# A change to a kernel

A Trainium2 kernel in Tile for eight cores. Each change is traced through the code before it is run; then its result is given, and at the end why.

## The inputs

From the reference program:

~~~python
D_MODEL = 1024
BATCH = 1
SEQ = 512
DEPTH = 2
GRID_W = 64
CTX_LEN = 256
FOUR_GROUPS = 4
FOUR_GROUP_W = D_MODEL // 16
FOUR_WIDTH = FOUR_GROUPS * FOUR_GROUP_W
RET_HEADS = 4
RET_HEAD_DIM = (3 * D_MODEL // 8) // 4
RET_WIDTH = RET_HEADS * RET_HEAD_DIM
NA_HEADS = 6
NA_HEAD_DIM = (3 * D_MODEL // 8) // 6
NA_WIDTH = NA_HEADS * NA_HEAD_DIM
PROJ_WIDTH = FOUR_WIDTH + 4 * RET_WIDTH + 3 * NA_WIDTH
SPLIT_IDX = (FOUR_WIDTH,
             FOUR_WIDTH + RET_WIDTH,
             FOUR_WIDTH + 2 * RET_WIDTH,
             FOUR_WIDTH + 3 * RET_WIDTH,
             FOUR_WIDTH + 4 * RET_WIDTH,
             FOUR_WIDTH + 4 * RET_WIDTH + NA_WIDTH,
             FOUR_WIDTH + 4 * RET_WIDTH + 2 * NA_WIDTH)
RET_CHUNK = 128
NA_WIN_ROWS = 8
NA_WIN_COLS = 16
NA_QBLOCK_COLS = 16
NA_KBLOCK_COLS = NA_QBLOCK_COLS + NA_WIN_COLS
D_FF = ((8 * D_MODEL // 3 + 255) // 256) * 256
ROPE_BASE = 10000.0
NORM_EPS = 1e-6
NEG_INF = -1e30
_drawn_inputs = setup_float32
def setup_float32(seed: int = 0) -> dict:
    key = jax.random.key(0)
    ks = jax.random.split(key, 20)
    nrm = lambda k, shape, s: jax.random.normal(k, shape, jnp.float32) * s
    gamma0 = 1.0 - 2.0 ** (-5.0 - np.arange(RET_HEADS))
    logit0 = jnp.asarray(np.log(gamma0 / (1.0 - gamma0)).astype(np.float32))
    return {
        "x": nrm(ks[0], (BATCH, SEQ, D_MODEL), 1.0),
        "c": nrm(ks[1], (BATCH, D_MODEL), 1.0),
        "ctx": nrm(ks[2], (BATCH, CTX_LEN, D_MODEL), 1.0),
        "c_ctx": nrm(ks[3], (D_MODEL,), 1.0),
        "w_ada": nrm(ks[4], (DEPTH, D_MODEL, 6 * D_MODEL), 0.5 * D_MODEL ** -0.5),
        "b_ada": nrm(ks[5], (DEPTH, 6 * D_MODEL), 0.01),
        "g_mix": 1.0 + nrm(ks[6], (DEPTH, D_MODEL), 0.05),
        "w_in": nrm(ks[7], (DEPTH, D_MODEL, PROJ_WIDTH), D_MODEL ** -0.5),
        "ret_decay_logit": logit0[None, None, :] + nrm(ks[8], (DEPTH, 2, RET_HEADS), 0.1),
        "ret_norm_g": 1.0 + nrm(ks[9], (DEPTH, RET_WIDTH), 0.05),
        "w_four": nrm(ks[10], (DEPTH, FOUR_WIDTH, FOUR_WIDTH), FOUR_WIDTH ** -0.5),
        "na_rpb": nrm(ks[11], (DEPTH, NA_HEADS, 2 * NA_WIN_ROWS - 1, 2 * NA_WIN_COLS - 1), 0.1),
        "w_out": nrm(ks[12], (DEPTH, D_MODEL, D_MODEL), D_MODEL ** -0.5),
        "g_ffn": 1.0 + nrm(ks[13], (DEPTH, D_MODEL), 0.05),
        "w1": nrm(ks[14], (DEPTH, D_MODEL, D_FF), D_MODEL ** -0.5),
        "w3": nrm(ks[15], (DEPTH, D_MODEL, D_FF), D_MODEL ** -0.5),
        "w2": nrm(ks[16], (DEPTH, D_FF, D_MODEL), D_FF ** -0.5),
        "g_final": 1.0 + nrm(ks[17], (D_MODEL,), 0.05),
    }
def setup_float32(seed=0):
    import zlib
    import numpy as np
    out = dict(_drawn_inputs(seed))
    spreads = {}
    factors = {'b_ada': 3.607, 'g_mix': 2.967, 'ret_norm_g': 6.584, 'na_rpb': 8.0, 'g_ffn': 6.245}
    for name, (base, spread) in spreads.items():
        noise = np.random.default_rng([zlib.crc32(name.encode()), seed]).standard_normal(out[name].shape)
        drawn = base * np.exp(spread * noise) if base else spread * noise
        out[name] = jnp.asarray(drawn.astype(out[name].dtype))
    for name, factor in factors.items():
        out[name] = (out[name] * factor).astype(out[name].dtype)
    return out
def setup_inputs():
    return {k: jnp.asarray(v).astype(jnp.bfloat16) for k, v in setup_float32(0).items()}
~~~

## The kernel

This version passes the check below.

~~~python
import numpy as np
import ml_dtypes
import concourse.bass as bass
from concourse import mybir
from concourse.expressions import s_assert_within, smax, smin
BF = mybir.dt.bfloat16
F32 = mybir.dt.float32
I32 = mybir.dt.int32
ACT = mybir.ActivationFunctionType
ALU = mybir.AluOpType
AX = mybir.AxisListType
G8 = [list(range(8))]
D = 1024
NEG = -1e30
EPS = 1e-6
KS = 96 ** -0.5
def input_shard_spec():
    c8 = ("core_a", "core_b", "hbm")
    return {
        "x": (None, None, c8),
        "ctx": (None, None, c8),
        "w_out": (None, None, c8),
        "w1": (None, None, c8),
        "w3": (None, None, c8),
        "w2": (None, c8, None),
        "g_mix": (None, c8),
        "g_ffn": (None, c8),
        "g_final": (c8,),
    }
def _tables():
    bf = ml_dtypes.bfloat16
    p = np.arange(128)
    ident = np.eye(128)
    tok = np.arange(512)
    nat = (tok % 8) * 64 + tok // 8
    row, col = nat // 64, nat % 64
    inv = 10000.0 ** (-np.arange(24) / 24.0)
    ar, ac = inv[:, None] * row[None], inv[:, None] * col[None]
    cos = np.zeros((128, 512)); sin = np.zeros((128, 512))
    cos[:96] = np.concatenate([np.cos(ar), np.cos(ar), np.cos(ac), np.cos(ac)])
    sin[:96] = np.concatenate([np.sin(ar), np.sin(ar), np.sin(ac), np.sin(ac)])
    perm = np.zeros((128, 128))
    for b in (0, 48):
        for i in range(24):
            perm[b + 24 + i, b + i] = -1.0
            perm[b + i, b + 24 + i] = 1.0
    w = np.arange(64)
    aw = 2 * np.pi * np.outer(w, w) / 64
    cw = np.zeros((128, 128))
    cw[:64, :64] = np.cos(aw); cw[:64, 64:] = -np.sin(aw)
    masks = []
    for j, c0 in ((0, 0), (1, 8), (3, 32)):
        cq = 16 * j + p // 8
        ws = np.clip(cq - 8, 0, 48)
        kc = c0 + np.arange(256) // 8
        masks.append((kc[None] >= ws[:, None]) & (kc[None] < ws[:, None] + 16))
    cb = np.concatenate([ident, perm, cw, cos, sin] + [np.where(m, 0.0, NEG) for m in masks], 1).astype(bf)
    nj = np.stack([nat[kb * 128 + p] for kb in range(4)], 1)
    lj = np.stack([p, p + 128], 1)
    m2 = np.stack([p < 64, p >= 64], 1)
    cf = np.concatenate([ident, nj, lj, m2], 1).astype(np.float32)
    def dft(n, pos):
        a = 2 * np.pi * ((pos[:, None] * pos[None]) % n) / n
        t = np.stack([np.cos(a), np.sin(a)], 1) / np.sqrt(n * 64.0)
        return np.ascontiguousarray(t.reshape(n // 128, 128, 2, n).transpose(1, 0, 2, 3)).astype(bf)
    return cb, cf, dft(512, nat), dft(256, np.arange(256))
def kernel(tc, ins, outs):
    nc = tc.nc
    pid = nc.partition_id()
    from contextlib import ExitStack
    es = ExitStack()
    with es:
        const = es.enter_context(tc.sbuf_pool(name="const", bufs=1))
        wp = es.enter_context(tc.sbuf_pool(name="wp", bufs=1))
        wk = es.enter_context(tc.sbuf_pool(name="wk", bufs=2))
        big = es.enter_context(tc.sbuf_pool(name="big", bufs=1))
        rxp = es.enter_context(tc.sbuf_pool(name="rxp", bufs=3))
        ps = es.enter_context(tc.psum_pool(name="ps", bufs=1))
        _body(tc, nc, ins, outs, pid, const, wp, wk, big, rxp, ps)
def _body(tc, nc, ins, outs, pid, const, wp, wk, big, rxp, ps):
    V, S, P, T = nc.vector, nc.scalar, nc.gpsimd, nc.tensor
    b4 = pid % 4
    isb = pid // 4
    bb = smax(pid, 4) - 4
    hs = bb + bb // 2
    qoff = smin(pid, 4) * 96 + isb * 1152 + hs * 64 + 256
    goff = smin(pid, 4) * 96 + bb * 64 + 1408 - isb * 1792
    qoff = s_assert_within(qoff, 256, 2048)[0]
    goff = s_assert_within(goff, 0, 1696)[0]
    hs = s_assert_within(hs, 0, 4)[0]
    cbn, cfn, dln, dcn = _tables()
    cb = const.tile([128, cbn.shape[1]], BF, name="cb")
    cf = const.tile([128, cfn.shape[1]], F32, name="cf")
    tdl = const.tile([128, 4, 2, 512], BF, name="tdl")
    tdc = const.tile([128, 2, 2, 256], BF, name="tdc")
    ident, perm, cw = cb[:, 0:128], cb[:, 128:256], cb[:, 256:384]
    cosT, sinT = cb[:, 384:896], cb[:, 896:1408]
    msk = lambda v: cb[:, 1408 + 256 * v:1664 + 256 * v]
    identf = cf[:, 0:128]
    nj = lambda kb: cf[:, 128 + kb:129 + kb]
    lj = lambda lb: cf[:, 132 + lb:133 + lb]
    hm = lambda h: cf[:, 134 + h:135 + h]
    onesb = const.tile([128, 128], BF, name="onesb")
    onesf = const.tile([128, 128], F32, name="onesf")
    V.memset(onesb[:], 1.0)
    V.memset(onesf[:], 1.0)
    prow = const.tile([14, 128], BF, name="prow")
    prow2 = const.tile([5, 128], BF, name="prow2")
    P.memset(prow2[:], 0.0)
    ld = nc.sync.dma_start
    la = nc.scalar.dma_start
    cbd = nc.inline_tensor(cbn, name="tab_cb")
    nc_cf = nc.inline_tensor(cfn, name="tab_cf")
    cv = const.tile([128, 2, 8], BF, name="cv")
    la(out=cv[:, 0, :], in_=ins["c"][0].rearrange("(p k) -> p k", k=8))
    la(out=cv[:, 1, :], in_=ins["c_ctx"][:].rearrange("(p k) -> p k", k=8))
    la(out=prow[0:12, :], in_=ins["b_ada"][:, :].rearrange("l (j n) -> (l j) n", j=6)[:, bass.ds(pid * 128, 128)])
    la(out=prow[12:14, :], in_=ins["g_mix"][:, :])
    wada = [wp.tile([128, 8, 6, 128], BF, name=f"wada{l}", tag="wada") for l in range(2)]
    def load_ada(l, j0, j1):
        src = ins["w_ada"][l].rearrange("(p k) (j n) -> p k j n", k=8, j=6)
        return [ld(out=wada[l][:, :, j, :], in_=src[:, :, j, bass.ds(pid * 128, 128)]) for j in range(j0, j1)]
    load_ada(0, 0, 2)
    xin = const.tile([128, 6, 128], BF, name="xin")
    ld(out=xin[:, 0:2, :], in_=ins["ctx"][0].rearrange("(t p) f -> p t f", p=128))
    ld(out=xin[:, 2:6, :], in_=ins["x"][0].rearrange("(t p) f -> p t f", p=128))
    csil = const.tile([128, 8, 2], BF, name="csil")
    cth = const.tile([128, 2, 8], F32, name="cth")
    S.activation(cth[:], cv[:], ACT.Tanh, scale=0.5)
    V.tensor_scalar(cth[:], cth[:], 0.5, 0.5, ALU.mult, ALU.add)
    V.tensor_tensor(csil[:], cth[:].rearrange("p v k -> p k v"), cv[:].rearrange("p v k -> p k v"), ALU.mult)
    la(out=cb[:, 0:128], in_=cbd[:, 0:128])
    la(out=cf[:, 128:], in_=nc_cf[:, 128:])
    dk = const.tile([128, 4], BF, name="dk")
    ld(out=dk[:].rearrange("p (l d) -> p l d", l=2),
       in_=ins["ret_decay_logit"][:, :, bass.ds(b4, 1)].rearrange("l d o -> o l d").broadcast_to([128, 2, 2]))
    ld(out=cf[:, 0:128], in_=nc_cf[:, 0:128])
    win = [wp.tile([128, 8, 4, 128], BF, name=f"win{l}", tag="win") for l in range(2)]
    wo = [wp.tile([128, 8, 128], BF, name=f"wo{l}") for l in range(2)]
    woh = [wp.tile([128, 2, 128], BF, name=f"woh{l}") for l in range(2)]
    wtop = [wp.tile([128, 2, 128], BF, name=f"wtop{l}") for l in range(2)]
    wf = [wp.tile([128, 2, 256], BF, name=f"wf{l}") for l in range(2)]
    w1 = [wp.tile([128, 8, 352], BF, name=f"w1{l}", tag="w1") for l in range(2)]
    w3 = [wp.tile([128, 8, 352], BF, name=f"w3{l}", tag="w3") for l in range(2)]
    w2 = [wp.tile([128, 3, 1024], BF, name=f"w2{l}", tag="w2") for l in range(2)]
    for l in range(2):
        P.memset(wo[l][64:128, 0:4, :], 0.0)
        P.memset(woh[l][:], 0.0)
    FULL, HALF = [0, 2, 3, 5], [1, 4]
    def load_win(l):
        v = ins["w_in"][l].rearrange("(k p) c -> p k c", p=128)
        r = [ld(out=win[l][:, :, j, :], in_=v[:, :, bass.ds(qoff + 384 * j, 128)]) for j in range(3)]
        return r + [ld(out=win[l][:, :, 3, :], in_=v[:, :, bass.ds(goff, 128)])]
    def load_wo(l):
        w = ins["w_out"][l]
        r = [ld(out=wo[l][0:96, 0:4, :], in_=w[256:640, :].rearrange("(h p) c -> p h c", p=96))]
        for i in range(4):
            r.append(ld(out=wo[l][0:64, 4 + i, :], in_=w[640 + 64 * FULL[i]:704 + 64 * FULL[i], :]))
        for i in range(2):
            r.append(ld(out=woh[l][0:64, i, :], in_=w[640 + 64 * HALF[i]:704 + 64 * HALF[i], :]))
        r.append(ld(out=wtop[l][:], in_=w[0:256, :].rearrange("(t p) c -> p t c", p=128)))
        r.append(ld(out=wf[l][:], in_=ins["w_four"][l].rearrange("(t p) c -> p t c", p=128)))
        return r
    erow = const.tile([128, 2, 2, 288], BF, name="erow")
    zer = const.tile([128, 288], BF, name="zer")
    P.memset(zer[:], 0.0)
    rown = nc.dram_tensor("rpbown", [2, 2, 15, 32], BF)
    rscr = [nc.dram_tensor(f"rpbscr{i}", [128, 288], BF) for i in range(4)]
    def rpb_spread():
        for i in range(4):
            ld(out=bass.AP(rscr[i], 1, [[2305, 16], [288, 8], [1, 256]]),
               in_=bass.AP(rown, i * 480 + 7 * 32, [[0, 16], [-32, 8], [1, 256]]))
    def rpb_fetch():
        for i in range(4):
            ld(out=erow[:, i // 2, i % 2, :], in_=rscr[i][:, :])
    load_win(0)
    ld(out=prow2[0:2, :], in_=ins["g_ffn"][:, :])
    ld(out=prow2[2:3, :], in_=ins["g_final"][:].unsqueeze(0))
    ld(out=prow2[3:5, 0:96], in_=ins["ret_norm_g"][:, bass.ds(b4 * 96, 96)])
    ld(out=rown[:, :, :, 31:32], in_=zer[0:60, 0:1])
    for l in range(2):
        ld(out=rown[l, :, :, 0:31], in_=ins["na_rpb"][l][bass.ds(hs, 2), :, :])
    for i in range(4):
        ld(out=rscr[i][:, :], in_=zer[:])
    rpb_spread()
    rpb_fetch()
    dep = mybir.DependencyInfo(mybir.DependencyClass.Sync, mybir.DependencyReason.DATA)
    def load_ffn(l, kk):
        v1, v3 = [ins[n][l].rearrange("(k p) c -> p k c", p=128) for n in ("w1", "w3")]
        q = [ld(out=w1[l][:, k:k + kk, :], in_=v1[:, k:k + kk, :]) for k in range(0, 8, kk)]
        q += [ld(out=w3[l][:, k:k + kk, :], in_=v3[:, k:k + kk, :]) for k in range(0, 8, kk)]
        q += [ld(out=w2[l][:, t, :], in_=ins["w2"][l][t * 128:(t + 1) * 128, :]) for t in range(2)]
        return q + [ld(out=w2[l][0:96, 2, :], in_=ins["w2"][l][256:352, :])]
    def pace(q, gate, n):
        for i, x in enumerate(q):
            tc.add_manual_dep(x.ins, (gate if i < n else q[i - n]).ins.name, dep, reason="pace")
    def late_loads(gate):
        q = [ld(out=cb[:, 128:], in_=cbd[:, 128:])]
        q.append(ld(out=tdc[:], in_=nc.inline_tensor(dcn, name="tab_dc")[:, :, :, :]))
        q += load_wo(0)
        q.append(ld(out=tdl[:], in_=nc.inline_tensor(dln, name="tab_dl")[:, :, :, :]))
        q += load_ada(0, 2, 6)
        q += load_ffn(0, 8)
        pace(q, gate, len(q))
    def paced_loads(gate):
        q = []
        hk = [slice(0, 4), slice(4, 8)]
        va = ins["w_ada"][1].rearrange("(p k) (j n) -> p k j n", k=8, j=6)
        vi = ins["w_in"][1].rearrange("(k p) c -> p k c", p=128)
        def ada_(*js):
            for j in js:
                for k in hk:
                    q.append(ld(out=wada[1][:, k, j, :], in_=va[:, k, j, bass.ds(pid * 128, 128)]))
        ada_(0, 1, 4, 5)
        for j in range(4):
            for k in hk:
                q.append(ld(out=win[1][:, k, j, :], in_=vi[:, k, bass.ds(goff if j == 3 else qoff + 384 * j, 128)]))
        ada_(2, 3)
        q.extend(load_wo(1))
        pace(q, gate, 2)
    lnk = const.tile([128, 1], F32, name="lnk")
    P.memset(lnk[:], float(np.log(KS)))
    rowp = const.tile([128, 512], F32, name="rowp")
    delta = const.tile([128, 1280], F32, name="delta")
    P.iota(rowp[:], [[1, 64], [64, 8]], base=0, channel_multiplier=0, allow_small_or_imprecise_dtypes=True)
    P.iota(delta[:, 0:896], [[1, 112], [64, 8]], base=-48, channel_multiplier=0, allow_small_or_imprecise_dtypes=True)
    P.iota(delta[:, 896:1280], [[1, 384]], base=-128, channel_multiplier=-1, allow_small_or_imprecise_dtypes=True)
    P.tensor_scalar(delta[:, 0:896], delta[:, 0:896], nj(0), None, ALU.subtract)
    Bp = [big.tile([128, 2, 3, 256], BF, name=f"Bp{l}") for l in range(2)]
    junk = const.tile([128, 1], F32, name="junk")
    def table(f, src):
        S.activation(junk[:], src, f)
    def mm(name="mm"):
        return ps.tile([128, 512], F32, name="pmm", tag="mm", bufs=3)
    def po():
        return ps.tile([128, 512], F32, name="pso", tag="o", bufs=3)
    def pt(dt=F32):
        n = 512 if dt == F32 else 1024
        return ps.tile([128, n], dt, name="pst", tag="t", bufs=2)
    mhalf = const.tile([128, 2], F32, name="mhalf")
    P.memset(mhalf[:], -0.5)
    def rsqrt(out, in_):
        P.tensor_tensor(out, in_, mhalf[:], ALU.pow)
    def rsqrt_v(out, x):
        y, a, t, m = [wk.tile([128, 2], I32 if i == 0 else F32, name=f"rq{i}", bufs=3)[:] for i in range(4)]
        V.tensor_scalar(y, x.bitcast(I32), -0.5, 1597463007.0, ALU.mult, ALU.add)
        yf = y.bitcast(F32)
        V.tensor_tensor(a, yf, yf, ALU.mult)
        V.tensor_scalar(m, yf, 0.375, None, ALU.mult)
        V.tensor_tensor(t, a, x, ALU.mult)
        V.scalar_tensor_tensor(a, t, -10.0 / 3.0, t, ALU.add, ALU.mult)
        V.scalar_tensor_tensor(out, a, 5.0, m, ALU.add, ALU.mult)
    trig = []
    def exchange(*xs):
        with tc.collective(replica_groups=G8, shared_outs=[x[1] for x in xs], sems=len(xs)) as cc:
            inc = []
            for (kind, dst, src, _), r in zip(xs, cc.sems):
                kw = {"repeat": "R p f -> S p R f"} if kind == "g" else {"rearrange": "R p S f -> S p R f"}
                inc.append(cc.remote_dma_broadcast_einops(dst, src, remote_sem=r, **kw))
                trig.append(cc.last_trigger)
            for (kind, dst, src, _), r, i in zip(xs, cc.sems, inc):
                cc.wait_inc(r, i, acquire=[dst])
        return [x[3] for x in xs]
    pp = const.tile([128, 24], F32, name="pp")
    tp = pt(BF)
    T.transpose(tp[:, 0:14], prow[:], ident[0:14, 0:14])
    V.tensor_copy(pp[:, 0:12], tp[:, 0:12])
    V.tensor_scalar(pp[:, 12:14], tp[:, 12:14], 32.0, None, ALU.mult)
    ada = [const.tile([128, 6, 2], F32, name=f"ada{l}") for l in range(2)]
    gsm = [const.tile([128, 2], F32, name=f"gsm{l}") for l in range(2)]
    gsf = [const.tile([128, 2], F32, name=f"gsf{l}") for l in range(2)]
    def do_ada(l, j0, j1):
        p = pt()
        for j in range(j0, j1):
            for k in range(8):
                T.matmul(p[:, 2 * j:2 * j + 2], lhsT=wada[l][:, k, j, :], rhs=csil[:, k, :], start=k == 0, stop=k == 7)
        for j in range(j0, j1):
            V.tensor_scalar(ada[l][:, j, :], p[:, 2 * j:2 * j + 2], pp[:, 6 * l + j:6 * l + j + 1], None, ALU.add)
        for (j, gs, gi) in ((1, gsm[l], 12 + l), (4, gsf[l], 14 + l)):
            if j0 <= j < j1:
                V.tensor_scalar(gs[:], ada[l][:, j, :], 1.0, pp[:, gi:gi + 1], ALU.add, ALU.mult)
    do_ada(0, 0, 2)
    xr = const.tile([128, 768], F32, name="xr")
    tx = pt(BF)
    for t in range(6):
        T.transpose(tx[:, t * 128:(t + 1) * 128], xin[:, t, :], ident)
    V.tensor_copy(xr[:, 0:256], tx[:, 0:256])
    for t in range(4):
        cp = V.tensor_copy if t < 2 else S.copy
        cp(xr[:, 256:768].rearrange("p (c r) -> p r c", r=8)[:, 2 * t:2 * t + 2, :],
                      tx[:, 256 + t * 128:384 + t * 128].rearrange("p (r c) -> p r c", r=2))
    CH = [(0, 1), (256, 0), (512, 0)]
    def warm(n, src=None):
        src = pays[2][:].bitcast(BF) if src is None else src
        w = pt()
        for i in range(n):
            T.matmul(w[:, 0:256], lhsT=onesb[:], rhs=src[:, 0:256], start=i == 0, stop=i == n - 1)
    def new_pay():
        return wk.tile([128, 131], F32, name="pay", bufs=3)
    last = []
    def prep_x(c, gs, sh, payf):
        c0, v = CH[c]
        x = xr[:, c0:c0 + 256]
        pay = payf[:].bitcast(BF)
        sq = wk.tile([128, 256], BF, name="sq")
        S.activation(sq[:], x, ACT.Square)
        V.tensor_scalar(pay[:, 0:256], x, gs[:, v:v + 1], None, ALU.mult)
        V.tensor_copy(pay[:, 256:258], sh)
        p = pt()
        for t in range(2):
            T.matmul(p[:, t:t + 1], lhsT=sq[:, t * 128:(t + 1) * 128], rhs=onesb[:, 0:1], start=True, stop=True)
        last.append(V.tensor_scalar(payf[:, 129:131], p[:, 0:2], D * EPS / 8, None, ALU.add))
    def xX(payf):
        rx = rxp.tile([128, 8, 131], F32, name="rx", bufs=4)
        return "g", rx[:], payf[:], rx
    def xM(c):
        rm = rxp.tile([128, 8, 384], BF, name="rm", bufs=2)
        return "g", rm[:], mixp[c][:], rm
    def xA(snd):
        rr = rxp.tile([128, 8, 256], BF, name="rr", bufs=2)
        return "a", rr[:], snd[:], rr
    def send_x(c, gs, sh):
        payf = new_pay()
        prep_x(c, gs, sh, payf)
        return exchange(xX(payf))[0]
    evac, mark, hold = [], [None], [None]
    def held(x):
        if hold[0] is not None:
            tc.add_manual_dep(x.ins, hold[0].ins.name, dep, reason="order")
        return x
    def stats(rxf, rsq=None, after=None):
        ss = wk.tile([128, 2], F32, name="ss")
        r = V.tensor_reduce(ss[:], rxf[:, :, 129:131].rearrange("p r t -> p t r"), AX.X, ALU.add)
        if after is not None:
            tc.add_manual_dep(r.ins, after.ins.name, dep, reason="order")
        rs = wk.tile([128, 2], F32, name="rs", bufs=4)
        (rsq or rsqrt)(rs[:], ss[:])
        dg = wk.tile([128, 256], F32, name="dg")
        for t in range(2):
            V.tensor_scalar(dg[:, t * 128:(t + 1) * 128], identf, rs[:, t:t + 1], None, ALU.mult)
        return rs, dg
    def spread(dg):
        p = pt()
        T.matmul(p[:, 0:256], lhsT=onesf[:], rhs=dg[:], start=True, stop=True)
        rb = wk.tile([128, 256], F32, name="rb", bufs=3)
        S.copy(rb[:], p[:, 0:256])
        return rb
    pays = [new_pay() for c in range(3)]
    for c in range(3):
        prep_x(c, gsm[0], ada[0][:, 0, :], pays[c])
    rx1 = exchange(*[xX(p) for p in pays])
    late_loads(trig[2])
    lgt = const.tile([128, 4], F32, name="lgt")
    nlg = const.tile([128, 4], F32, name="nlg")
    ksid = const.tile([128, 128], BF, name="ksid")
    tmp4 = const.tile([128, 4], F32, name="tmp4")
    lg4 = const.tile([128, 12], F32, name="lg4")
    EL = [big.tile([128, 1280 if l == 0 else 896], BF, name=f"EL{l}") for l in range(2)]
    Dx = [big.tile([128, 2, 512], BF, name=f"Dx{l}") for l in range(2)]
    def params():
        tp2 = pt(BF)
        T.transpose(tp2[:, 0:5], prow2[:], ident[0:5, 0:5])
        V.tensor_scalar(pp[:, 14:17], tp2[:, 0:3], 32.0, None, ALU.mult)
        V.tensor_scalar(pp[:, 17:19], tp2[:, 3:5], 0.5 * 96 ** 0.5, None, ALU.mult)
    def log_gamma():
        e, t, t2, q = tmp4, lg4[:, 0:4], lg4[:, 4:8], lg4[:, 8:12]
        V.tensor_scalar(e[:], dk[:], -1.0, None, ALU.mult)
        V.tensor_tensor(e[:], e[:], dk[:], ALU.min)
        S.activation(e[:], e[:], ACT.Exp)
        V.tensor_scalar(t, e[:], 2.0, None, ALU.add)
        V.reciprocal(t, t)
        V.tensor_tensor(t, t, e[:], ALU.mult)
        V.tensor_tensor(t2, t, t, ALU.mult)
        V.tensor_scalar(q, t2, 1.0 / 13, None, ALU.mult)
        for c in (11, 9, 7, 5, 3):
            V.scalar_tensor_tensor(q, q, 1.0 / c, t2, ALU.add, ALU.mult)
        V.scalar_tensor_tensor(q, q, 1.0, t, ALU.add, ALU.mult)
        V.tensor_scalar(lgt[:], dk[:], 0.0, None, ALU.min)
        V.scalar_tensor_tensor(lgt[:], q, -2.0, lgt[:], ALU.mult, ALU.add)
        V.tensor_scalar(nlg[:], lgt[:], -1.0, None, ALU.mult)
        V.tensor_scalar(ksid[:], ident, KS, None, ALU.mult)
    dsc = const.tile([2, 2, 6], F32, name="dsc")
    def decay_cols():
        for l in range(2):
            d = dsc[:, l, :]
            P.tensor_scalar(d[:, 4:5], lgt[0:2, 2 * l:2 * l + 1], identf[0:2, 0:1], None, ALU.mult)
            P.tensor_scalar(d[:, 5:6], lgt[0:2, 2 * l + 1:2 * l + 2], identf[0:2, 1:2], None, ALU.mult)
            P.tensor_tensor(d[:, 0:1], d[:, 4:5], d[:, 5:6], ALU.subtract)
            P.tensor_scalar(d[:, 1:2], d[:, 5:6], 512.0, None, ALU.mult)
            P.tensor_tensor(d[:, 2:3], d[:, 5:6], d[:, 4:5], ALU.subtract)
            P.tensor_scalar(d[:, 3:4], d[:, 4:5], 256.0, float(np.log(KS)), ALU.mult, ALU.add)
    a2s = [const.tile([128, 896], F32, name=f"da2{l}") for l in range(2)]
    def decay_ctx():
        a2 = wk.tile([128, 384], F32, name="da2", bufs=1)
        i = V.tensor_scalar(a2[:], delta[:, 896:1280], nlg[:, 1:2], None, ALU.mult)
        tc.add_manual_dep(i.ins, last[2].ins.name, dep, reason="order")
        V.scalar_tensor_tensor(a2[:], delta[:, 896:1280], lgt[:, 0:1], a2[:], ALU.mult, ALU.min)
        S.activation(EL[0][:, 896:1280], a2[:], ACT.Exp, bias=lnk[:])
        V.tensor_tensor(EL[0][:, 1024:1152], EL[0][:, 1024:1152], ksid[:], ALU.add)
    def decay_a(l):
        a2 = a2s[l]
        S.activation(a2[:], delta[:, 0:896], ACT.Copy, scale=nlg[:, 2 * l + 1:2 * l + 2])
        V.scalar_tensor_tensor(a2[:], delta[:, 0:896], lgt[:, 2 * l:2 * l + 1], a2[:], ALU.mult, ALU.min)
    def decay_b(l):
        er = wk.tile([2, 512], BF, name="de1", bufs=1)
        kk = wk.tile([2, 256], BF, name="de2", bufs=1)
        d = dsc[:, l, :]
        S.activation(er[:], rowp[0:2, :], ACT.Exp, bias=d[:, 1:2], scale=d[:, 0:1])
        S.activation(kk[:], delta[0:2, 1024:1280], ACT.Exp, bias=d[:, 3:4], scale=d[:, 2:3])
        S.activation(EL[l][:, 0:896], a2s[l][:], ACT.Exp, bias=lnk[:])
        P.tensor_tensor(EL[l][:, 384:512], EL[l][:, 384:512], ksid[:], ALU.add)
        for lb in range(2):
            p = po()
            T.matmul(p[:], lhsT=kk[:, lb * 128:(lb + 1) * 128], rhs=er[:], start=True, stop=True)
            V.tensor_copy(Dx[l][:, lb, :], p[:])
    def bias(l):
        for h in range(2):
            for v, off in ((0, 0), (1, -8), (2, -16)):
                e = erow[:, l, h, off + 16:off + 272].rearrange("p (r t) -> p t r", r=8)
                P.tensor_tensor(Bp[l][:, h, v, :].rearrange("p (t r) -> p t r", r=8), e,
                                msk(v).rearrange("p (t r) -> p t r", r=8), ALU.add)
    def fold(l):
        wft = wk.tile([128, 2, 256], BF, name="wft")
        tq = pt(BF)
        for i in range(2):
            for j in range(2):
                T.transpose(tq[:, (j * 2 + i) * 128:(j * 2 + i + 1) * 128], wf[l][:, i, j * 128:(j + 1) * 128], ident)
        V.tensor_copy(wft[:].rearrange("p j i -> p (j i)"), tq[:, 0:512])
        pf = mm()
        for g in range(4):
            for j in range(2):
                T.matmul(pf[64:128, g * 128:(g + 1) * 128], lhsT=wft[:, j, g * 64:(g + 1) * 64], rhs=wtop[l][:, j, :],
                         start=j == 0, stop=j == 1)
        V.tensor_copy(wo[l][64:128, 4:8, :].rearrange("p g c -> p (g c)"), pf[64:128, :])
    qT = big.tile([128, 768], BF, name="qT")
    kT = big.tile([128, 768], BF, name="kT")
    gT = big.tile([128, 768], BF, name="gT")
    vt = big.tile([128, 6, 130], BF, name="vt")
    P.memset(vt[:, :, 0:1], 0.0)
    P.memset(vt[:, :, 129:130], 0.0)
    mixp = [big.tile([128, 384], BF, name=f"mixp{c}") for c in range(3)]
    for c in range(3):
        P.memset(mixp[c][:], 0.0)
    bcol = [const.tile([128, 4, 2], F32, name=f"bcol{l}") for l in range(2)]
    vb = [const.tile([128, 2, 128], F32, name=f"vb{l}") for l in range(2)]
    dests = {0: qT, 1: kT, 3: gT}
    def inproj(l, c, rx, done):
        c0, v = CH[c]
        rs, dg = stats(rx, rsqrt_v if l == 0 else None, evac[-1] if l == 0 and c else None)
        rx = rx[:].bitcast(BF)
        js = [1] if (l == 1 and c == 0) else [1, 0, 3]
        pj = {}
        def group(j):
            n = 256 if j in done else 258
            p = pj[j] = mm()
            for k in range(8):
                T.matmul(p[:, 0:n], lhsT=win[l][:, k, j, :], rhs=rx[:, k, 0:n], start=k == 0, stop=k == 7)
            if j not in done:
                done.add(j)
                S.copy(bcol[l][:, j, :], p[:, 256:258])
        for j in js[:2]:
            group(j)
        rb = spread(dg)
        for j in js:
            if j not in pj:
                group(j)
            t = wk.tile([128, 256], F32, name="ipt")
            evac.append(V.tensor_tensor(t[:], pj[j][:, 0:256], rb[:], ALU.mult))
            S.activation(dests[j][:, c0:c0 + 256], t[:], ACT.Identity, bias=bcol[l][:, j, v:v + 1])
        if c == 0:
            p = mm()
            for vv in range(2):
                for k in range(8):
                    T.matmul(p[:, vv * 128:(vv + 1) * 128], lhsT=rx[:, k, 256 + vv:257 + vv].broadcast_to([128, 128]),
                             rhs=win[l][:, k, 2, :], start=k == 0, stop=k == 7)
            V.tensor_copy(vb[l][:].rearrange("p a b -> p (a b)"), p[:, 0:256])
        for t in range(2):
            p = mm()
            for k in range(8):
                T.matmul(p[:, 0:128], lhsT=rx[:, k, t * 128:(t + 1) * 128], rhs=win[l][:, k, 2, :], start=k == 0, stop=k == 7)
            mark[0] = V.scalar_tensor_tensor(vt[:, c0 // 128 + t, 1:129], p[:, 0:128], rs[:, t:t + 1], vb[l][:, v, :], ALU.mult, ALU.add)
    def rope(c):
        c0, q0 = c * 256, (c - 1) * 256
        for src, dst in ((kT, kr), (qT, qr)):
            p = po()
            held(T.matmul(p[0:96, 0:256], lhsT=perm[0:96, 0:96], rhs=src[0:96, c0:c0 + 256], start=True, stop=True))
            a = wk.tile([128, 256], BF, name="ra")
            b = wk.tile([128, 256], BF, name="rb2")
            held(V.tensor_tensor(a[0:96, :], src[0:96, c0:c0 + 256], cosT[0:96, q0:q0 + 256], ALU.mult))
            V.tensor_tensor(b[0:96, :], p[0:96, 0:256], sinT[0:96, q0:q0 + 256], ALU.mult)
            V.tensor_tensor(dst[0:96, q0:q0 + 256], a[0:96, :], b[0:96, :], ALU.add)
    qr = big.tile([128, 512], BF, name="qr")
    kr = big.tile([128, 512], BF, name="kr")
    def mixtiles():
        return {"W": wk.tile([128, 1536], BF, name="mW"), "sg": wk.tile([128, 256], BF, name="sg", bufs=3),
                "sm": wk.tile([128, 4], F32, name="msm", bufs=3), "on": wk.tile([128, 192], BF, name="mon", bufs=3)}
    def ret1(l, c, X):
        c0 = c * 256
        W = X["W"][:].rearrange("p (k f) -> p k f", f=256)
        if c:
            u = slice((c - 1) * 256, c * 256)
            keys = [(kT[0:96, lb * 128:(lb + 1) * 128], Dx[l][:, lb, u], lb) for lb in range(2)]
            keys += [(kr[0:96, kb * 128:(kb + 1) * 128], EL[l][:, 384 - 128 * kb + (c - 1) * 256:640 - 128 * kb + (c - 1) * 256], 2 + kb) for kb in range(4)]
            qq = qr[0:96, u]
        else:
            keys = [(kT[0:96, lb * 128:(lb + 1) * 128], EL[l][:, 1024 - 128 * lb:1280 - 128 * lb], lb) for lb in range(2)]
            qq = qT[0:96, 0:256]
        th = wk.tile([128, 256], BF, name="sgt")
        held(S.activation(th[0:96, :], gT[0:96, c0:c0 + 256], ACT.Tanh, scale=0.5))
        for n in range(0, len(keys), 2):
            p = po()
            i = keys[n][2]
            for m in range(2):
                held(T.matmul(p[:, m * 256:(m + 1) * 256], lhsT=keys[n + m][0], rhs=qq, start=True, stop=True))
            for m in range(2):
                V.tensor_tensor(W[:, i + m, :], p[:, m * 256:(m + 1) * 256], keys[n + m][1], ALU.mult)
        V.scalar_tensor_tensor(X["sg"][0:96, :], th[0:96, :], 1.0, gT[0:96, c0:c0 + 256], ALU.add, ALU.mult)
    def ret2(l, c, X):
        W = X["W"][:].rearrange("p (k f) -> p k f", f=256)
        nk = 6 if c else 2
        ss, rs = X["sm"][:, 0:2], X["sm"][:, 2:4]
        o = po()
        for t in range(2):
            for i in range(nk):
                T.matmul(o[:, t * 96:(t + 1) * 96], lhsT=W[:, i, t * 128:(t + 1) * 128], rhs=vt[:, i, 1:97],
                         start=i == 0, stop=i == nk - 1)
            j = wk.tile([128, 96], BF, name="rjunk")
            S.activation(j[:], o[:, t * 96:(t + 1) * 96], ACT.Square, accum_out=ss[:, t:t + 1])
        (V if c else P).tensor_scalar(ss, ss, 96 * EPS, None, ALU.add)
        (rsqrt_v if c else rsqrt)(rs, ss)
        for t in range(2):
            S.activation(X["on"][:, t * 96:(t + 1) * 96], o[:, t * 96:(t + 1) * 96], ACT.Copy, scale=rs[:, t:t + 1])
    def ret3(l, c, X):
        tq = pt(BF)
        for t in range(2):
            T.transpose(tq[0:96, t * 128:(t + 1) * 128], X["on"][:, t * 96:(t + 1) * 96], ident)
        V.scalar_tensor_tensor(mixp[c][0:96, 0:256], tq[0:96, 0:256],
                               pp[0:96, 17 + l:18 + l], X["sg"][0:96, :], ALU.mult, ALU.mult)
    PC = {0: [(2, 0, 128, 0), (3, 0, 128, 128)], 1: [(3, 0, 128, 64), (2, 64, 128, 0), (4, 0, 64, 192)],
          2: [(4, 0, 128, 64), (3, 64, 128, 0), (5, 0, 64, 192)], 3: [(4, 0, 128, 0), (5, 0, 128, 128)]}
    WS = {0: 0, 1: 64, 2: 192, 3: 256}
    qz = big.tile([128, 2, 768], BF, name="qz")
    def qsplit(c):
        for h in range(2):
            held(V.tensor_scalar(qz[:, h, c * 256:(c + 1) * 256], qT[:, c * 256:(c + 1) * 256], hm(h), 0.125, ALU.mult, ALU.mult))
    vx = big.tile([128, 2, 130], BF, name="vx")
    def vmix():
        for b in range(2):
            P.tensor_copy(vx[64:128, b, :], vt[64:128, 2 + b, :])
            P.tensor_copy(vx[0:64, b, :], vt[0:64, 4 + b, :])
    def units(c, par):
        return [(u, h, jj, 2 * (c - 1) + jj) for u, (h, jj) in enumerate(((par, 0), (par, 1), (1 - par, par)))]
    def pcs(c, j):
        if not c:
            return [(lb, 0, 128, lb * 128) for lb in range(2)]
        r = list(PC[j])
        r[1:1] = [(lb, 0, 128, 256 + lb * 128) for lb in range(2)]
        return r
    def na1(l, c, par, X):
        n = 256 if c else 0
        for u, h, jj, j in units(c, par):
            q = qz[:, h, c * 256 + jj * 128:c * 256 + (jj + 1) * 128]
            p = po()
            if c:
                var = {0: 0, 1: 1, 2: 1, 3: 2}[j]
                T.matmul(p[:, 0:256], lhsT=q, rhs=kT[:, 256 + WS[j]:512 + WS[j]], start=True, stop=False)
                T.matmul(p[:, 0:256], lhsT=ident, rhs=Bp[l][:, h, var, :], start=False, stop=True)
            T.matmul(p[:, n:n + 256], lhsT=q, rhs=kT[:, 0:256], start=True, stop=True)
            m = wk.tile([128, 1], F32, name="nm", bufs=3)
            V.tensor_reduce(m[:], p[:, 0:n + 256], AX.X, ALU.max, negate=True)
            S.activation(X["W"][:, u * 512:u * 512 + n + 256], p[:, 0:n + 256], ACT.Exp, bias=m[:], accum_out=X["sm"][:, u:u + 1])
    def na2(l, c, par, X, mid=()):
        n = 256 if c else 0
        o = po()
        rc = wk.tile([128, 4], F32, name="nrc")
        for u, h, jj, j in units(c, par):
            pieces = pcs(c, j)
            tq = pt(BF)
            for i, (vi, r0, r1, w) in enumerate(pieces):
                i = min(i, 3)
                T.transpose(tq[r0:r1, i * 128:(i + 1) * 128], X["W"][:, u * 512 + w:u * 512 + w + r1 - r0], ident)
            pT = wk.tile([128, 512], BF, name="npT", bufs=3)
            cp = S.copy if u == 1 else V.tensor_copy
            cp(pT[:, 0:n + 256], tq[:, 0:n + 256])
            vo = 1 + 64 * h
            if u < len(mid):
                mid[u]()
            np_ = min(len(pieces), 4)
            for i in range(np_):
                vv = vx[:, j - 1, vo:vo + 64] if pieces[i][1] else vt[:, pieces[i][0], vo:vo + 64]
                T.matmul(o[:, u * 64:(u + 1) * 64], lhsT=pT[:, i * 128:(i + 1) * 128], rhs=vv, start=i == 0, stop=i == np_ - 1)
            V.reciprocal(rc[:, u:u + 1], X["sm"][:, u:u + 1])
            V.tensor_scalar(X["on"][:, u * 64:(u + 1) * 64], o[:, u * 64:(u + 1) * 64], rc[:, u:u + 1], None, ALU.mult)
    def na3(l, c, par, X):
        tq = pt(BF)
        for u in range(3):
            T.transpose(tq[0:64, u * 128:(u + 1) * 128], X["on"][:, u * 64:(u + 1) * 64], ident)
        S.copy(mixp[c][0:64, 0:384], tq[0:64, 0:384])
    xc = big.tile([128, 6, 128], BF, name="xc")
    def four_a(c):
        p = po()
        for t in range(2):
            held(T.matmul(p[:, t * 128:(t + 1) * 128], lhsT=gT[:, c * 256 + t * 128:c * 256 + (t + 1) * 128], rhs=cw, start=True, stop=True))
        V.tensor_copy(xc[:, 2 * c:2 * c + 2, :].rearrange("p t f -> p (t f)"), p[:, 0:256])
    def four_b(c):
        for f in four_parts(c, 1):
            f()
    def four_parts(c, n):
        o = []
        ts = [(t, s) for t in range(4 if c else 2) for s in range(2)]
        def part(i):
            if i == 0:
                o.append(po())
            m = len(ts) // n
            for t, s in ts[i * m:(i + 1) * m]:
                tab = tdl[:, t, s, (c - 1) * 256:c * 256] if c else tdc[:, t, s, :]
                T.matmul(o[0][64:128, 0:256], lhsT=xc[:, (2 if c else 0) + t, s * 64:(s + 1) * 64], rhs=tab,
                         start=(t, s) == ts[0], stop=(t, s) == ts[-1])
            if i == n - 1:
                S.copy(mixp[c][64:128, 0:256], o[0][64:128, 0:256])
        return [lambda i=i: part(i) for i in range(n)]
    def arms(fa, fb):
        with tc.If(pid < 4) as cmp:
            fa()
        with cmp.Else():
            with tc.If(pid % 2 < 1) as cmp2:
                fb(0)
            with cmp2.Else():
                fb(1)
    def outproj(l, c, rm, payf):
        c0, v = CH[c]
        p = mm()
        for k in range(8):
            T.matmul(p[:, 0:256], lhsT=wo[l][:, k, :], rhs=rm[:, k, 0:256], start=k == 0, stop=False)
        for h in range(2):
            for par in range(2):
                T.matmul(p[:, par * 128:(par + 1) * 128], lhsT=woh[l][:, h, :], rhs=rm[:, 4 + 2 * h + par, 256:384],
                         start=False, stop=h == 1 and par == 1)
        x = xr[:, c0:c0 + 256]
        V.scalar_tensor_tensor(x, p[:, 0:256], ada[l][:, 2, v:v + 1], x, ALU.mult, ALU.add)
        prep_x(c, gsf[l], ada[l][:, 3, :], payf)
    fb = [const.tile([128, 6, 2], F32, name=f"fb{l}") for l in range(2)]
    MT = [(0, 128), (128, 128), (256, 96)]
    def up(l, c, rx, first, act):
        c0, v = CH[c]
        rs, dg = stats(rx)
        rx = rx[:].bitcast(BF)
        n = 258 if first else 256
        rb = None
        for m, (f0, fw) in enumerate(MT):
            pr = []
            for i, w in enumerate((w1[l], w3[l])):
                p = mm()
                for k in range(8):
                    T.matmul(p[0:fw, 0:n], lhsT=w[:, k, f0:f0 + fw], rhs=rx[:, k, 0:n], start=k == 0, stop=k == 7)
                if first:
                    S.copy(fb[l][0:fw, m * 2 + i, :], p[0:fw, 256:258])
                pr.append(p)
            rb = rb or spread(dg)
            t1 = wk.tile([128, 256], F32, name="t1")
            t3 = wk.tile([128, 256], F32, name="t3")
            s1 = wk.tile([128, 256], F32, name="s1")
            V.tensor_tensor(t1[0:fw, :], pr[0][0:fw, 0:256], rb[0:fw, :], ALU.mult)
            S.activation(s1[0:fw, :], t1[0:fw, :], ACT.Silu, bias=fb[l][0:fw, m * 2, v:v + 1])
            V.tensor_tensor(t3[0:fw, :], pr[1][0:fw, 0:256], rb[0:fw, :], ALU.mult)
            V.scalar_tensor_tensor(act[0:fw, m, :], t3[0:fw, :], fb[l][0:fw, m * 2 + 1, v:v + 1], s1[0:fw, :], ALU.add, ALU.mult)
    def down(l, act, snd):
        for s in range(0, 8, 2):
            p = mm()
            for e in range(2):
                for m, (f0, fw) in enumerate(MT):
                    T.matmul(p[:, e * 256:(e + 1) * 256], lhsT=w2[l][0:fw, m, (s + e) * 128:(s + e + 1) * 128],
                             rhs=act[0:fw, m, :], start=m == 0, stop=m == 2)
            S.copy(snd[:, s:s + 2, :].rearrange("p s f -> p (s f)"), p[:])
    def ffn_reduce(l, c, rr):
        c0, v = CH[c]
        p = mm()
        for k in range(8):
            T.matmul(p[:, 0:256], lhsT=ident, rhs=rr[:, k, :], start=k == 0, stop=k == 7)
        x = xr[:, c0:c0 + 256]
        V.scalar_tensor_tensor(x, p[:, 0:256], ada[l][:, 5, v:v + 1], x, ALU.mult, ALU.add)
    def final(c):
        c0, v = CH[c]
        x = xr[:, c0:c0 + 256]
        payf = new_pay()
        pay = payf[:].bitcast(BF)
        sq = wk.tile([128, 256], BF, name="sq")
        xg = wk.tile([128, 256], BF, name="xg")
        S.activation(sq[:], x, ACT.Square)
        V.tensor_scalar(xg[:], x, pp[:, 16:17], None, ALU.mult)
        p = pt()
        for t in range(2):
            T.matmul(p[:, t:t + 1], lhsT=sq[:, t * 128:(t + 1) * 128], rhs=onesb[:, 0:1], start=True, stop=True)
        V.tensor_scalar(payf[:, 128:130], p[:, 0:2], D * EPS / 8, None, ALU.add)
        tq = pt(BF)
        for t in range(2):
            T.transpose(tq[:, t * 128:(t + 1) * 128], xg[:, t * 128:(t + 1) * 128], ident)
        V.tensor_copy(pay[:, 0:256], tq[:, 0:256])
        rff = rxp.tile([128, 8, 131], F32, name="rx", bufs=4)
        exchange(("g", rff[:, :, 0:130], payf[:, 0:130], None))
        rf = rff[:].bitcast(BF)
        ss = wk.tile([128, 2], F32, name="ss")
        V.tensor_reduce(ss[:], rff[:, :, 128:130].rearrange("p r t -> p t r"), AX.X, ALU.add)
        rs = wk.tile([128, 2], F32, name="rs", bufs=4)
        rsqrt(rs[:], ss[:])
        ov = outs[0][0].rearrange("(r c) f -> c r f", r=8)
        for t in range(2):
            y = wk.tile([128, 1024], BF, name="y")
            src = rf[:, :, t * 128:(t + 1) * 128]
            V.tensor_scalar(y[:].rearrange("p (r f) -> p r f", r=8), src, rs[:, t:t + 1], None, ALU.mult)
            cc = (c0 - 256 + t * 128) // 8
            nc.sync.dma_start(out=ov[cc:cc + 16, :, :], in_=y[:])
    new_snd = lambda: wk.tile([128, 8, 256], BF, name="snd")
    new_act = lambda: wk.tile([128, 3, 256], BF, name="act")
    done = set()
    log_gamma()
    decay_cols()
    warm(20)
    with tc.If(pid < 4):
        decay_ctx()
        decay_a(0)
        decay_b(0)
    inproj(0, 0, rx1[0], done)
    inproj(0, 1, rx1[1], done)
    with tc.If(pid > 3):
        bias(0)
    inproj(0, 2, rx1[2], done)
    params()
    hold[0] = mark[0]
    X0, X1, X2 = mixtiles(), mixtiles(), None
    def stage(*fs):
        def fa():
            for k, l, c, X in fs:
                {1: ret1, 2: ret2, 3: ret3}[k](l, c, X)
        def fb(par):
            for k, l, c, X in fs:
                {1: na1, 2: na2, 3: na3}[k](l, c, par, X)
        return fa, fb
    def phase(fs, ea=None, eb=None, pa=None, pb=None):
        fa, fb = stage(*fs)
        def a():
            if pa:
                pa()
            fa()
            if ea:
                ea()
        def b(par):
            if pb:
                pb()
            fb(par)
            if eb:
                eb()
        arms(a, b)
    phase([(1, 0, 0, X0)], pb=lambda: qsplit(0), ea=lambda: (rope(1), rope(2)), eb=lambda: (four_a(0), qsplit(1)))
    hold[0] = None
    fold(0)
    phase([(2, 0, 0, X0), (1, 0, 1, X1)], eb=lambda: (four_b(0), qsplit(2), vmix(), bias(1)))
    X2 = mixtiles()
    do_ada(0, 2, 6)
    phase([(3, 0, 0, X0), (2, 0, 1, X1), (1, 0, 2, X2)], eb=lambda: (four_a(1), four_a(2)))
    (rm0,) = exchange(xM(0))
    pay0, pay1 = new_pay(), new_pay()
    outproj(0, 0, rm0, pay0)
    rx3 = {}
    (rx3[0],) = exchange(xX(pay0))
    paced_loads(trig[-1])
    phase([(3, 0, 1, X1), (2, 0, 2, X2)], ea=lambda: (decay_a(1), decay_b(1)), pb=lambda: four_b(1))
    (rm1,) = exchange(xM(1))
    act0, snd0 = new_act(), new_snd()
    table(ACT.Silu, mixp[1][:, 0:1])
    up(0, 0, rx3[0], True, act0)
    phase([(3, 0, 2, X2)], eb=lambda: four_b(2))
    (rm2,) = exchange(xM(2))
    outproj(0, 1, rm1, pay1)
    (rx3[1],) = exchange(xX(pay1))
    down(0, act0, snd0)
    (rr0,) = exchange(xA(snd0))
    pay2, payn = new_pay(), new_pay()
    outproj(0, 2, rm2, pay2)
    (rx3[2],) = exchange(xX(pay2))
    act1, snd1 = new_act(), new_snd()
    up(0, 1, rx3[1], False, act1)
    do_ada(1, 0, 2)
    do_ada(1, 4, 6)
    ffn_reduce(0, 0, rr0)
    prep_x(0, gsm[1], ada[1][:, 0, :], payn)
    down(0, act1, snd1)
    rx1 = {}
    rx1[0], rr1 = exchange(xX(payn), xA(snd1))
    act2, snd2 = new_act(), new_snd()
    up(0, 2, rx3[2], False, act2)
    ffn_reduce(0, 1, rr1)
    pay1 = new_pay()
    prep_x(1, gsm[1], ada[1][:, 0, :], pay1)
    down(0, act2, snd2)
    rx1[1], rr2 = exchange(xX(pay1), xA(snd2))
    done = set()
    inproj(1, 0, rx1[0], done)
    do_ada(1, 2, 4)
    fold(1)
    table(ACT.Exp, vb[1][:, 0, 0:1])
    ffn_reduce(0, 2, rr2)
    rx1[2] = send_x(2, gsm[1], ada[1][:, 0, :])
    pace(load_ffn(1, 4), trig[-1], 2)
    inproj(1, 1, rx1[1], done)
    arms(lambda: rope(1), lambda par: (qsplit(1), four_a(1)))
    inproj(1, 2, rx1[2], done)
    X1, X2 = mixtiles(), mixtiles()
    def mix_a():
        rope(2)
        ret1(1, 1, X1)
        ret2(1, 1, X1)
        ret1(1, 2, X2)
        ret3(1, 1, X1)
    def mix_b(par):
        na1(1, 1, par, X1)
        qsplit(2)
        vmix()
        four_a(2)
        na2(1, 1, par, X1, four_parts(1, 2))
        na3(1, 1, par, X1)
        na1(1, 2, par, X2)
    arms(mix_a, mix_b)
    (rm1,) = exchange(xM(1))
    phase([(2, 1, 2, X2)], eb=lambda: four_b(2))
    phase([(3, 1, 2, X2)])
    (rm2,) = exchange(xM(2))
    table(ACT.Silu, mixp[2][:, 0:1])
    pay1, pay2 = new_pay(), new_pay()
    outproj(1, 1, rm1, pay1)
    (rx3[1],) = exchange(xX(pay1))
    warm(8, pay1[:].bitcast(BF))
    outproj(1, 2, rm2, pay2)
    (rx3[2],) = exchange(xX(pay2))
    act1, act2, snd1, snd2 = new_act(), new_act(), new_snd(), new_snd()
    up(1, 1, rx3[1], True, act1)
    down(1, act1, snd1)
    (rr1,) = exchange(xA(snd1))
    up(1, 2, rx3[2], False, act2)
    ffn_reduce(1, 1, rr1)
    final(1)
    down(1, act2, snd2)
    (rr2,) = exchange(xA(snd2))
    ffn_reduce(1, 2, rr2)
    final(2)
~~~

## The check

Each version is built for the chip and then run in the instruction-level simulator with its race detector on. The run must end, and the outputs must be finite and agree with the reference within bounds. A version can fail by a data race, a semaphore race, a deadlock, NaN or inf, wrong values, a read of memory that it has not written, or a refusal by the build. The simulator fills memory that was never written with NaN and refuses most reads of bytes that still belong to an earlier tile. Tile gives a tile its slot at its first write; tiles of one tag take their slots in the order in which the code first writes them, while other ready work may be reordered; a deadlock over slots is found when the kernel is built.

## Change 1, to the kernel above

~~~diff
--- before.py
+++ after.py
@@ -727,7 +727,7 @@
     inproj(0, 2, rx1[2], done)
     params()
     hold[0] = mark[0]
-    X0, X1, X2 = mixtiles(), mixtiles(), None
+    X0, X1 = mixtiles(), mixtiles()
     def stage(*fs):
         def fa():
             for k, l, c, X in fs:
@@ -751,26 +751,60 @@
             if eb:
                 eb()
         arms(a, b)
-    phase([(1, 0, 0, X0)], pb=lambda: qsplit(0), ea=lambda: (rope(1), rope(2)), eb=lambda: (four_a(0), qsplit(1)))
+    X2 = mixtiles()
+    def mix0_a():
+        ret1(0, 0, X0)
+        rope(1)
+        ret2(0, 0, X0)
+        rope(2)
+        ret1(0, 1, X1)
+        ret3(0, 0, X0)
+    def mix0_b(par):
+        qsplit(0)
+        na1(0, 0, par, X0)
+        four_a(0)
+        qsplit(1)
+        vmix()
+        bias(1)
+        na2(0, 0, par, X0, four_parts(0, 2))
+        na3(0, 0, par, X0)
+        na1(0, 1, par, X1)
+    def mix1_a():
+        ret2(0, 1, X1)
+        ret3(0, 1, X1)
+    def mix1_b(par):
+        four_a(1)
+        four_a(2)
+        na2(0, 1, par, X1, four_parts(1, 2))
+        na3(0, 1, par, X1)
+    def mix2_a():
+        ret1(0, 2, X2)
+        ret2(0, 2, X2)
+        ret3(0, 2, X2)
+        decay_a(1)
+        decay_b(1)
+    def mix2_b(par):
+        qsplit(2)
+        na1(0, 2, par, X2)
+        na2(0, 2, par, X2, four_parts(2, 2))
+        na3(0, 2, par, X2)
+    arms(mix0_a, mix0_b)
     hold[0] = None
+    (rm0,) = exchange(xM(0))
     fold(0)
-    phase([(2, 0, 0, X0), (1, 0, 1, X1)], eb=lambda: (four_b(0), qsplit(2), vmix(), bias(1)))
-    X2 = mixtiles()
     do_ada(0, 2, 6)
-    phase([(3, 0, 0, X0), (2, 0, 1, X1), (1, 0, 2, X2)], eb=lambda: (four_a(1), four_a(2)))
-    (rm0,) = exchange(xM(0))
+    arms(mix1_a, mix1_b)
+    (rm1,) = exchange(xM(1))
     pay0, pay1 = new_pay(), new_pay()
     outproj(0, 0, rm0, pay0)
     rx3 = {}
     (rx3[0],) = exchange(xX(pay0))
     paced_loads(trig[-1])
-    phase([(3, 0, 1, X1), (2, 0, 2, X2)], ea=lambda: (decay_a(1), decay_b(1)), pb=lambda: four_b(1))
-    (rm1,) = exchange(xM(1))
+    arms(mix2_a, mix2_b)
+    (rm2,) = exchange(xM(2))
     act0, snd0 = new_act(), new_snd()
     table(ACT.Silu, mixp[1][:, 0:1])
     up(0, 0, rx3[0], True, act0)
-    phase([(3, 0, 2, X2)], eb=lambda: four_b(2))
-    (rm2,) = exchange(xM(2))
     outproj(0, 1, rm1, pay1)
     (rx3[1],) = exchange(xX(pay1))
     down(0, act0, snd0)
~~~

### Trace

Step 1. Hunks.
- `X0, X1 = mixtiles(), mixtiles()` drops the `None`; `X2 = mixtiles()` moves ahead of the first arms. Tags mW (bufs 2), sg, msm, mon (bufs 3).
- New `mix0_a/b`, `mix1_a/b`, `mix2_a/b` replace four layer-0 phases. They touch W, qz, xc, vx, Bp[1], kr, qr, mixp, and PSUM tags "o" and "t".
- `exchange(xM(0))` moves ahead of `fold(0)` and `do_ada(0, 2, 6)`. `exchange(xM(1))` moves ahead of `outproj(0, 0, ...)`. `exchange(xM(2))` moves ahead of `up(0, 0, ...)`. Tag rm (bufs 2).
- `decay_a(1)`, `decay_b(1)` move to `mix2_a`; `qsplit(2)` to `mix2_b`; `vmix` and `bias(1)` to `mix0_b`; `four_b` becomes `four_parts(c, 2)`.

Step 2. Does X2 lack a slot? mW takes the pool default of 2 buffers, and three mixtiles exist. A slot is given at first write, not at `tile()`. First writes: X0["W"] in `ret1(0, 0, X0)` or `na1(0, 0, par, X0)`, X1["W"] near the end of mix0, X2["W"] in mix2. X0["W"] is last read in `ret2(0, 0, X0)` or `na2(0, 0, ...)`, both inside mix0. So the slot is free two arms earlier and the early `mixtiles()` call costs nothing. sg, msm and mon have three buffers. The layer-1 `X1, X2 = mixtiles(), mixtiles()` come after mix2.

Step 3. Arm a of mix0. `ret1(0, 0, X0)` reads kT and qT columns 0:256 and `EL[l][:, 1024 - 128 * lb:1280 - 128 * lb]`: 1024:1280 and 896:1152, written by `decay_ctx`. `ret2(0, 0)` has nk = 2, so it reads W blocks 0 and 1, the two that were written (keys index 0 and 1), and vt blocks 0 and 1. Then `ret1(0, 1, X1)` reads `kr[0:96, kb * 128:(kb + 1) * 128]` for kb 0..3, columns 0:512. `rope(1)` writes kr 0:256 and `rope(2)` writes 256:512; both stand before it in the list. For kb = 3 the EL slice is 0:256, for kb = 0 it is 384:640; both lie under 896, written by `decay_b(0)`. Dx[0] 0:256 comes from the same call. `ret3(0, 0, X0)` needs pp column 17, written by `params()` ahead of the arms. All written.

Step 4. Arm b of mix0. `qsplit(0)` before `na1(0, 0)`: qz 0:256 ready. `qsplit(1)` precedes `na1(0, 1)`, which reads qz 256:512 and kT up to 512 + 256 = 768, all from `inproj(0, 2, ...)`. Bp[0] comes from `bias(0)`. `vmix` copies vt blocks 2..5, written by inproj of chunks 1 and 2; vx is first read by `na2(0, 1)` in mix1. `bias(1)` needs erow and msk, loaded earlier, and runs on GPSIMD with SBUF operands only. `four_a(0)` writes xc 0:2 before `four_parts(0, 2)` reads it.

Step 5. `four_parts(0, 2)` by hand: ts has 2 × 2 = 4 entries, m = 2. part(0) issues (0,0) with start, then (0,1); part(1) issues (1,0) and (1,1) with stop, then copies to mixp[0][64:128]. For c = 1 and 2 there are 8 entries, m = 4: entry 0 starts, entry 7 stops. na2 calls `mid[u]()` for u = 0 and 1, so both parts always run. No entry is lost.

Step 6. Can the two open accumulations harm each other? The Trainium skill's PSUM page says a start clears written-bits over the whole bank in the quadrants touched. The four tile is a `po()` tile of [128, 512] F32, 2 KiB, one whole bank; na2's `o` is another `po()` tile. Two banks of three in tag "o". First writes: four's tile at u = 0, then na2's `o`. The following `na1(0, 1)` opens three more, each freed by its own Exp; na2's `o` is freed after u = 2 by `V.tensor_scalar(X["on"]...`. The third slot keeps things moving, and no holder waits for a later tile. Separate banks answer the collision question too.

Step 7. Does mix1_b have all of xc? `four_parts(1, 2)` reads `xc[:, 2 + t]` for t 0..3, blocks 2:6. `four_a(1)` writes 2:4 and `four_a(2)` 4:6, just before. mix2 reuses the same xc. In `mix1_a`, `ret2(0, 1)` has nk = 6: blocks 0..5 of X1["W"] were written by three pair loops in mix0. In mix1_b, na2 reads X1["W"] 0:1536 and sm 0:3, written by `na1(0, 1)` in mix0 on the same core with the same par.

Step 8. mix2: `qsplit(2)` writes qz 512:768, then `na1(0, 2)` reads it. units give j = 2 and 3, pieces of vt 2..5 and vx block j − 1 = 1 for j = 2; written. `tdl[..., 256:512]` is in range. `ret1(0, 2)` reads EL up to 384 + 256 + 256 = 896 and Dx 256:512. `decay_b(1)` fills EL[1], Dx[1], first read in layer 1. a2s[1] has its own tile; de1 and de2 had their last use in `decay_b(0)`.

Step 9. Held edges. `hold[0] = mark[0]` now also binds `ret1(0, 1)` and nothing before mark[0] depends on those instructions, so an edge from an earlier vt write cannot close a cycle. It is `None` from `exchange(xM(0))` on.

Step 10. rm has 2 slots for rm0, rm1, rm2. Order now: M0, M1, `outproj(0, 0, rm0, pay0)`, X0, M2, `outproj(0, 1, rm1, pay1)`. rm2 needs rm0's slot, last read by the matmuls of `outproj(0, 0)`, which need only rm0, `fold(0)` and `do_ada(0, 2, 6)`, all ahead of M2 in the code. Every core runs the same exchange order, outside the arms. Could a peer overwrite rm0 early? rm2 is a shared_out of a tracked collective, `acquire=[dst]`; the inside of `tc.collective` is not printed. The dependency it must carry, rm2 after rm0's reads, is the one already wanted by code that reuses two slots for three tiles. No cyclic wait appears in the order.

Step 11. Consumers outside. `fold(0)` writes wo[0][64:128, 4:8] before outproj reads it; gsf[0] and ada j = 2, 3 come from `do_ada(0, 2, 6)`, before outproj. `paced_loads(trig[-1])` follows X0, so its gate is still the X0 trigger. wada[1] shares wada[0]'s slot, last read by `do_ada(0, 2, 6)`, earlier. win[1] follows all layer-0 inproj. pay and rx tags keep their first-write order: X0, X1, X2 chunks.

Step 12. Are mixp payloads complete at each send? mixp[0]: `ret3(0, 0)`, or `na3` plus part(1), in mix0. mixp[1] in mix1, mixp[2] in mix2; the rest is zeroed by `P.memset(mixp[c][:], 0.0)`. `table(ACT.Silu, mixp[1][:, 0:1])` reads a filled tile and writes only junk. Silu possibly placed earlier costs table loads, not values.

Step 13. Weighing. No new engine operand form and no new pool space. Every reader found its writer ahead of it. The riskiest new access is rm2 landing in rm0's slot while M1 is already outstanding, closed by `outproj(0, 0, rm0, pay0)` standing before `exchange(xM(2))`; next is the split accumulation, closed by its own `po()` bank. What remains is the unprinted bookkeeping of collectives in the new order M0, M1, X0, M2. The forecast is that the version passes.

Verdict before the run: it passes the check (chance of passing: 88 in 100).

### Result

The version passed the check.

## Why change 1 passed

A near version read memory that it had not written, or went out of bounds:

~~~text
concourse.bass_interp.WorkerFailure: Worker process crashed during simulation: 6 (exit code 1), 7 (exit code 1), 8 (exit code 1)
Worker 6 raised RuntimeError: Attempt to read data for sbuf tensor xc_346 (id: 90) accessed memory that's uninitialized
(The other workers' errors are in this exception's `raised`, and on stderr.)
~~~

From that version to this one:

~~~diff
--- before.py
+++ after.py
@@ -775,4 +775,5 @@
     def mix1_b(par):
         four_a(1)
+        four_a(2)
         na2(0, 1, par, X1, four_parts(1, 2))
         na3(0, 1, par, X1)
@@ -786,5 +787,4 @@
         qsplit(2)
         na1(0, 2, par, X2)
-        four_a(2)
         na2(0, 2, par, X2, four_parts(2, 2))
         na3(0, 2, par, X2)
~~~

Chunk 1's Fourier sum needs both latent chunks. In `four_parts(1, 2)`, `ts` has `t` from 0 to 3, and the stationary operand is `xc[:, (2 if c else 0) + t, ...]`, so blocks 2 to 5 are read. `four_a(c)` writes only `xc[:, 2 * c:2 * c + 2, :]`: `four_a(1)` gives 2 and 3, `four_a(2)` gives 4 and 5. In this version `mix1_b` calls both before `na2(0, 1, par, X1, four_parts(1, 2))`, so every block has a writer first.

The near version had `four_a(2)` in `mix2_b`, after mix1. Part 0 takes `t` 0 and 1; part 1 takes `t` 2 and 3, hence blocks 4 and 5, whose first writer came later. The message names that tensor: "xc_346 ... accessed memory that's uninitialized". It does not name the instruction; part 1's matmuls in `mix1_b` are the likely reader. Only the Else arm of `pid < 4` runs it. The rule is the check's: never-written memory holds NaN, and a version can fail by a read of memory that it has not written.

`qsplit(2)` could safely stay in `mix2_b`, because `na1(0, 1, ...)` reads only `qz` columns 256 to 511.

On a chip. No chip run of this version is shown, and a pass in the simulator leaves that open.

The trace in hindsight. The forecast was right. Step 7 decided it, with the right writers and blocks.

False: Step 1, "replace four layer-0 phases": five are removed. Step 4, "kT up to 512 + 256 = 768": for `c` = 1, `j` is 0 or 1, and `WS[1]` = 64 ends at 576; and "all from `inproj(0, 2, ...)`" fails, since `qz` 256:512 comes from chunk 1. Step 8, "pieces of vt 2..5": `na2(0, 2)` reads `vt` 0, 1, 4, 5 directly, with `vx` block 1. Step 10, the matmuls "need only rm0, `fold(0)` and `do_ada(0, 2, 6)`": they also need `wo` and `woh` from `load_wo(0)`, and `do_ada` serves the later add. Step 13, "riskiest new access": it is not new, since the version before the change also sent `xM(2)` into rm0's slot ahead of `outproj(0, 1, rm1, pay1)`, with rm1 still unread.

Step 10 left the inside of `tc.collective` open; the pass settles the new exchange order for the simulator.

To carry over. When per-chunk producers are moved between stages, expand the consumer's block index: `four_parts(1, 2)` belongs to chunk 1 yet reads `xc` blocks from chunk 2, so `four_a(2)` must stand before it.
